# A change to a kernel

A Trainium2 kernel in raw Bass. Each change is traced through the code before it is run; then its result is given, and at the end why.

## The inputs

From the reference program:

~~~python
D_MODEL = 1024
BATCH = 1
SEQ = 256
DEPTH = 1
CHUNK = 64
CONV_WIDTH = 1024
CONV_K = 3
SSM_WIDTH = 512
SSM_GROUP = 16
SSM_GROUPS = SSM_WIDTH // SSM_GROUP
SSM_STATE = 64
DT_MIN = 1e-3
DT_MAX = 1e-1
N_BRANCHES = 2
IN_COLS = 3 * CONV_WIDTH + SSM_WIDTH + N_BRANCHES * D_MODEL
N_EXPERT_GROUPS = 4
EXPERTS_PER_GROUP = 8
N_EXPERTS = N_EXPERT_GROUPS * EXPERTS_PER_GROUP
EXPERT_FF = 512
TOP_K_INNER = 2
EPS = 1e-6
kernel_name = "hybrid_conv_s5_hiermoe_block"
_drawn_inputs = setup_inputs
def setup_inputs(seed: int = 0) -> dict:
    key = jax.random.key(seed)
    ks = jax.random.split(key, 24)
    f32 = jnp.float32
    nrm = lambda k, shape, scale: jax.random.normal(k, shape, f32) * scale
    L_, D = DEPTH, D_MODEL
    G, N, H = SSM_GROUPS, SSM_STATE, SSM_GROUP
    return {
        "x": nrm(ks[0], (BATCH, SEQ, D), 1.0),
        "norm_mix": 1.0 + nrm(ks[1], (L_, D), 0.01),
        "w_in": nrm(ks[2], (L_, D, IN_COLS), D ** -0.5),
        "conv_w": nrm(ks[3], (L_, CONV_K, 1, CONV_WIDTH), CONV_K ** -0.5),
        "conv_b": nrm(ks[4], (L_, CONV_WIDTH), 0.01),
        "w_conv_out": nrm(ks[5], (L_, CONV_WIDTH, D), CONV_WIDTH ** -0.5),
        "ssm_a_re": -0.5 + nrm(ks[6], (L_, G, N), 0.01),
        "ssm_a_im": jnp.pi * jnp.arange(N, dtype=f32)[None, None, :] + nrm(ks[7], (L_, G, N), 0.01),
        "ssm_log_dt": jax.random.uniform(ks[8], (L_, G), f32, math.log(DT_MIN), math.log(DT_MAX)),
        "ssm_b_re": nrm(ks[9], (L_, G, N, H), (2 * H) ** -0.5),
        "ssm_b_im": nrm(ks[10], (L_, G, N, H), (2 * H) ** -0.5),
        "ssm_c_re": nrm(ks[11], (L_, G, H, N), (2 * N) ** -0.5),
        "ssm_c_im": nrm(ks[12], (L_, G, H, N), (2 * N) ** -0.5),
        "ssm_d": nrm(ks[13], (L_, SSM_WIDTH), 1.0),
        "w_glu_a": nrm(ks[14], (L_, SSM_WIDTH, D), SSM_WIDTH ** -0.5),
        "w_glu_b": nrm(ks[15], (L_, SSM_WIDTH, D), SSM_WIDTH ** -0.5),
        "gate_bias": nrm(ks[16], (L_, N_BRANCHES, D), 0.01),
        "w_o": nrm(ks[17], (L_, D, D), D ** -0.5),
        "norm_ffn": 1.0 + nrm(ks[18], (L_, D), 0.01),
        "w_route_group": nrm(ks[19], (L_, D, N_EXPERT_GROUPS), D ** -0.5),
        "b_route_group": nrm(ks[20], (L_, N_EXPERT_GROUPS), 0.01),
        "w_route_expert": nrm(ks[21], (L_, D, N_EXPERTS), D ** -0.5),
        "b_route_expert": nrm(ks[22], (L_, N_EXPERTS), 0.01),
        "w_gate": nrm(jax.random.fold_in(ks[23], 0), (L_, N_EXPERTS, D, EXPERT_FF), D ** -0.5),
        "w_up": nrm(jax.random.fold_in(ks[23], 1), (L_, N_EXPERTS, D, EXPERT_FF), D ** -0.5),
        "w_down": nrm(jax.random.fold_in(ks[23], 2), (L_, N_EXPERTS, EXPERT_FF, D), EXPERT_FF ** -0.5),
        "norm_final": 1.0 + nrm(jax.random.fold_in(ks[23], 3), (D,), 0.01),
    }
def setup_inputs(seed=0):
    import zlib
    import numpy as np
    out = dict(_drawn_inputs(seed))
    spreads = {}
    factors = {'conv_b': 3.541,
     'ssm_a_re': 64.0,
     'ssm_log_dt': 16.452,
     'ssm_b_re': 25.32,
     'ssm_b_im': 17.075,
     'ssm_c_im': 12.059,
     'gate_bias': 8.0,
     'norm_ffn': 2.712,
     'b_route_group': 3.612,
     'b_route_expert': 8.0,
     'norm_final': 34.49,
     'ssm_a_im': 4.196,
     'ssm_c_re': 8.0}
    for name, (base, spread) in spreads.items():
        noise = np.random.default_rng([zlib.crc32(name.encode()), seed]).standard_normal(out[name].shape)
        drawn = base * np.exp(spread * noise) if base else spread * noise
        out[name] = __import__('jax').numpy.asarray(drawn.astype(out[name].dtype))
    for name, factor in factors.items():
        out[name] = (out[name] * factor).astype(out[name].dtype)
    return out
~~~

## The kernel

This version passes the check below. Parts that the changes do not touch are left out, as marked.

~~~python
from contextlib import ExitStack
import concourse.bass as bass
from concourse import mybir
D = 1024
T = 256
P = 128
KD = D // P
TB = T // P
SSM = 512
YB = SSM // P
GROUPS, STATE, GH = 32, 64, 16
ST = GROUPS * STATE // P
NEG, EG, NE = 4, 8, 32
FF = 512
KF = FF // P
EPS = 1e-6
UNIT = 4096
RING = 8
MIX_UNITS = 17
SLOTS = 32
PACK = P // SLOTS
PACKS = NE // PACK
PACK_UNITS = 12
BODY_PACKS = 2
BODY_UNITS = BODY_PACKS * PACK_UNITS
BODIES = PACKS // BODY_PACKS
ROUNDS = T // SLOTS
UNSELECTED = 1.0e4
TWO_PI = 6.283185307179586
PI_HI, PI_MID = 6.28125, 0.0019350051879882812
PI_LO = TWO_PI - PI_HI - PI_MID
ROUNDER = 12582912.0
PI_CLAMP = 3.1415925
EULER = 2.718281828459045
MASKED = -1.0e30
R_GMIX, R_CONVW, R_CONVB, R_GATEB, R_SSMD, R_ARE, R_AIM, N_ROWS = 0, 8, 32, 40, 56, 60, 76, 92
EVEN_BANKS, ODD_BANKS = (0, 1, 4, 5), (2, 3, 6, 7)
N_MAIN = 48
S5_LAG = 2
def mixer_schedule():
    order, step = [], 0
    for g in range(N_MAIN):
        order.append(("main", g))
        if g >= 4 and g % 2 == 0 and step < ST + S5_LAG:
            order.append(("s5", step))
            step += 1
    while step < ST + S5_LAG:
        order.append(("s5", step))
        step += 1
    return order
def block_kernel(nc, x_in, norm_mix, w_in, conv_w, conv_b, w_conv_out, a_re, a_im, log_dt, b_re, b_im,
# ... lines 52 to 56 left out
    ALU = mybir.AluOpType
    ACT = mybir.ActivationFunctionType
    AX = mybir.AxisListType
    SCHEDULE = mixer_schedule()
    ctx = ExitStack()
    with ctx:
        def sb(name, shape, dt=f32):
            return ctx.enter_context(nc.sbuf_tensor(name, shape, dt))
        def sem(name):
            return ctx.enter_context(nc.semaphore(name))
# ... lines 67 to 70 left out
        ident = sb("ident", [P, P])
        ones = sb("ones", [P, P])
        s5c = sb("s5c", [P, 16, ST])
        dt_t = sb("dt_t", [P, ST])
        eul = sb("eul", [P, ST])
        par_i = sb("par_i", [P, 1], i32)
        par = sb("par", [P, 2])
        ptmp = sb("ptmp", [P, 2, ST, 8])
        stat = sb("stat", [P, 12])
        halfneg = sb("halfneg", [P, 2])
        wr = sb("wr", [P, KD, NEG + NE])
        br = sb("br", [P, NEG + NE])
        rs = sb("rs", [P, 16, TB])
        iota = sb("iota", [P, NE])
        slot_no = sb("slot_no", [P, SLOTS])
        member = sb("member", [P, TB, NE], bf16)
        upper16 = sb("upper16", [P, P], bf16)
        ones16 = sb("ones16", [P, P], bf16)
        cnt_f = sb("cnt_f", [P, 1])
        most = sb("most", [P, 1], i32)
        def region(name, n):
            flat = sb(name, [P, n])
            def view(at, *shape):
                size = 1
                for d in shape:
                    size *= d
                assert at + size <= n
                names = "abcd"[:len(shape)]
                form = f"p ({' '.join(names)}) -> p {' '.join(names)}"
                return flat[:, at:at + size].rearrange(form, **dict(zip(names, shape)))
            return view
        x_region = region("x_region", UNIT)
        hT = x_region(TB * D, KD, T)
        x_sb = x_region(0, TB, D)
# ... lines 105 to 130 left out
        g_fin = y_region(0, D)
        conv_region = region("conv_region", 8 * T + 8)
        xs = conv_region(0, 2, T)
        v_sb = conv_region(2 * T, 2, T + 2)
        ct = conv_region(4 * T + 4, 2, T)
        gate = conv_region(6 * T + 4, 2, T)
        rt = conv_region(0, TB, 12, NE)
        sel = conv_region(768, TB, PACK, SLOTS)
        wsel = conv_region(1024, TB, PACK, SLOTS)
        wselT = conv_region(1280, TB, P)
        weight = conv_region(1536, TB, NE)
        rank = conv_region(1600, TB, NE)
        s5_region = region("s5_region", UNIT)
        BT = s5_region(0, YB, 2, P)
        CT = s5_region(1024, 2, YB, P)
# ... lines 146 to 152 left out
        bank = [ctx.enter_context(nc.psum_tensor(f"bank{i}", [P, 512], f32)) for i in range(8)]
# ... lines 154 to 176 left out
        hT_act = sem("hT_act")
        hT_dve = sem("hT_dve")
# ... lines 179 to 212 left out
        wo_psum = sem("wo_psum")
        x2_ready = sem("x2_ready")
        xg_dve = sem("xg_dve")
        xg_pool = sem("xg_pool")
        h2_ready = sem("h2_ready")
        h2T_psum = sem("h2T_psum")
        logits_psum = sem("logits_psum")
        expin_ready = sem("expin_ready")
        exp_ready = sem("exp_ready")
        member_ready = sem("member_ready")
        rank_psum = sem("rank_psum")
        most_ready = sem("most_ready")
        sel_ready = sem("sel_ready")
        wsel_ready = sem("wsel_ready")
# ... lines 227 to 245 left out
        EXTRAS = 3
        order = [(MIX_UNITS + i) % RING for i in range(BODY_UNITS)]
        SLOT_OF = [RING, RING + 1] + order[:RING] + [RING + 2] + order[RING:BODY_UNITS - EXTRAS]
        slots = [(ring[:, i, :], loaded[i]) for i in range(RING)]
        slots += list(zip((extra0, extra1, extra2), extra_in))
        MIX_FILLS = [len(range(i, MIX_UNITS, RING)) for i in range(RING)] + [0] * EXTRAS
        def last_in_slot(v):
            earlier = [w for w in range(v) if SLOT_OF[w] == SLOT_OF[v]]
            later = [w for w in range(BODY_UNITS) if SLOT_OF[w] == SLOT_OF[v]]
            return earlier[-1] if earlier else later[-1] - BODY_UNITS
        def mix_slot(u):
            return ring[:, u % RING, :]
        def mix_loaded(eng, u):
            eng.wait_ge(loaded[u % RING], 16 * (u // RING + 1))
        def w8(u):
            return mix_slot(u).rearrange("p (k n) -> p k n", k=KD)
        def w4(u):
            return mix_slot(u).rearrange("p (k n) -> p k n", k=4)
        U_U, U_XBC, U_CO, U_GA, U_GB, U_GLUB, U_GLUA, U_WO = 0, 1, 7, 9, 11, 13, 14, 15
        def psum_half(i):
            return bank[i // 2][:, (i % 2) * T:(i % 2) * T + T]
        def scaled_half(b, h):
            half = slice(512 * h, 512 * h + 512)
            return (h2[:, b, :, 64 * h:64 * h + 64].rearrange("p k q -> p q k"),
                    x_sb[:, b, half].rearrange("p (q k) -> p q k", k=KD),
                    g_ffn[:, half].rearrange("p (q k) -> p q k", k=KD))
        block = ctx.enter_context(nc.Block())
        @block.sync
        def _(sp):
            def in_cols(c0):
                return w_in[0].rearrange("(k p) n -> p k n", p=P)[:, :, c0:c0 + 512]
# ... lines 277 to 284 left out
            for r, n, src in ((R_GMIX, KD, norm_mix[0]), (R_CONVW, 3 * KD, conv_w[0].rearrange("a b c -> (a b c)")),
                              (R_CONVB, KD, conv_b[0]), (R_GATEB, 2 * KD, gate_bias[0].rearrange("a c -> (a c)")),
                              (R_SSMD, YB, ssm_d[0]), (R_ARE, ST, a_re[0].rearrange("g n -> (g n)")),
                              (R_AIM, ST, a_im[0].rearrange("g n -> (g n)"))):
                sp.dma_start(rows[r:r + n, :], src.rearrange("(r c) -> r c", c=P)).then_inc(rows_in, 16)
            sp.dma_start(logdt_row[:], log_dt[0:1, :]).then_inc(rows_in, 16)
            for u, src in enumerate(sources):
                if u == 1:
                    for i, part in enumerate((b_re, b_im)):
                        sp.dma_start(bld[:, i], part[0].rearrange("(t g) n h -> (g n) t h", g=2)).then_inc(b_in, 16)
                    for i, part in enumerate((c_re, c_im)):
                        sp.dma_start(cld[:, i], part[0].rearrange("(b g) h n -> (g h) b n", g=8)).then_inc(c_in, 16)
                if u == 5:
                    sp.dma_start(wr[:, :, 0:NEG], w_rg[0].rearrange("(p k) n -> p k n", p=P)).then_inc(route_in, 16)
                    sp.dma_start(wr[:, :, NEG:], w_re[0].rearrange("(p k) n -> p k n", p=P)).then_inc(route_in, 16)
                    sp.dma_start(br[:, 0:NEG], b_rg.to_broadcast([P, NEG])).then_inc(route_in, 16)
                    sp.dma_start(br[:, NEG:], b_re_.to_broadcast([P, NE])).then_inc(route_in, 16)
                if u >= RING:
                    sp.wait_ge(units_used, u - RING + 1)
                sp.dma_start(mix_slot(u).rearrange("p (k n) -> p k n", k=src.shape[1]), src).then_inc(loaded[u % RING], 16)
            gate_v = w_gate[0].rearrange("e (p k) n -> p e (k n)", p=P)
            up_v = w_up[0].rearrange("e (p k) n -> p e (k n)", p=P)
            down_v = w_down[0].rearrange("e (p c) n -> p e (c n)", p=P)
            def load_round(bodies_before):
                with sp.Fori(0, BODIES) as it:
                    for v in range(BODY_UNITS):
                        pk, w = v // PACK_UNITS, v % PACK_UNITS
                        dst, landed = slots[SLOT_OF[v]]
                        first = it * (BODY_PACKS * PACK) + pk * PACK
                        last = last_in_slot(v)
                        if SLOT_OF[v] == RING + 2:
                            sp.wait_ge(logits_psum, 1)
                            sp.wait_ge(h2_ready, TB)
                        elif last < 0 and SLOT_OF[v] < RING:
                            sp.wait_ge(units_used, MIX_UNITS - RING + v - 1)
                        sp.wait_ge(expert_units, (bodies_before + it + 1) * BODY_UNITS + (last + 1))
                        if w < 8:
                            view = gate_v if w % 2 == 0 else up_v
                            src = view[:, bass.ds(first, PACK), (w // 2) * 1024:(w // 2 + 1) * 1024]
                        else:
                            src = down_v[:, bass.ds(first, PACK), (w - 8) * D:(w - 7) * D]
                        sp.dma_start(dst.rearrange("p (e n) -> p e n", e=PACK), src).then_inc(landed, 16)
            sp.wait_ge(s_ready, ST)
            sp.wait_ge(q_used, ST)
            load_round(0)
            sp.wait_ge(most_ready, 1)
            most_r = sp.value_load(most[0:1, 0:1], min_val=0, max_val=T)
            with sp.Fori(1, ROUNDS) as rnd:
                with sp.If(most_r > rnd * SLOTS):
                    load_round(rnd * BODIES)
            for b, done in ((1, out_dve), (0, out_act)):
                sp.wait_ge(done, 1)
                sp.dma_start(out[0, b * P:(b + 1) * P, :], x_sb[:, b, :]).then_inc(stored, 16)
            sp.wait_ge(stored, 16 * TB)
        @block.gpsimd
        def _(pool):
            steps = [0]
            def link(ins):
                steps[0] += 1
                ins.then_inc(pool_step, 1)
                pool.wait_ge(pool_step, steps[0])
            nc.gpsimd.memset(halfneg[:], -0.5)
            nc.gpsimd.memset(eul[:], EULER)
            nc.gpsimd.memset(ones[:], 1.0)
            nc.gpsimd.memset(ones16[:], 1.0)
            nc.gpsimd.memset(zb, 0.0)
            nc.gpsimd.memset(v_sb, 0.0)
            nc.gpsimd.memset(lowT[:, 1], 0.0)
            nc.gpsimd.memset(highT[:, 1], 0.0)
            nc.gpsimd.memset(lowT[:, 0], 1.0)
            nc.gpsimd.memset(highT[:, 0], 1.0)
            link(nc.gpsimd.memset(ident[:], 0.0))
            nc.gpsimd.affine_select(out=ident[:], in_=ident[:], compare_op=ALU.not_equal, fill=1.0, base=0,
# ... lines 358 to 362 left out
            nc.gpsimd.iota(slot_no[:], pattern=[[1, SLOTS]], base=0, channel_multiplier=0,
                           allow_small_or_imprecise_dtypes=True).then_inc(slots_moved, 1)
            nc.gpsimd.iota(par_i[:], pattern=[[0, 1]], base=0, channel_multiplier=1).then_inc(consts, 1)
            pool.wait_ge(meansq, 1)
            nc.gpsimd.tensor_tensor(stat[:, 4:6], stat[:, 2:4], halfneg[:], ALU.pow).then_inc(rstd, 1)
            pool.wait_ge(cols_ready, 2)
            nc.gpsimd.tensor_tensor(dt_t[:], eul[:], s5c[:, 0, :], ALU.pow).then_inc(dt_ready, 1)
            pool.wait_ge(expo_ready, 1)
            nc.gpsimd.tensor_tensor(s5c[:, 2, :], eul[:], s5c[:, 1, :], ALU.pow).then_inc(rho_ready, 1)
            pool.wait_ge(powers_ready, 1)
            def rotations(b):
                if b >= 2:
                    pool.wait_ge(rot_used, b - 1)
                lo = [lowT[:, i, 4 * b:4 * b + 4, :].unsqueeze(2).to_broadcast([P, 4, 16, 16]) for i in range(2)]
                hi = [highT[:, i, 4 * b:4 * b + 4, :].unsqueeze(3).to_broadcast([P, 4, 16, 16]) for i in range(2)]
                o = [rot[:, b % 2, i].rearrange("p t (h l) -> p t h l", l=16) for i in range(2)]
                tmp = rtmp.rearrange("p t (h l) -> p t h l", l=16)
                nc.gpsimd.tensor_tensor(o[0], lo[0], hi[0], ALU.mult)
                link(nc.gpsimd.tensor_tensor(tmp, lo[1], hi[1], ALU.mult))
                link(nc.gpsimd.tensor_tensor(o[0], o[0], tmp, ALU.subtract))
                nc.gpsimd.tensor_tensor(o[1], lo[0], hi[1], ALU.mult)
                link(nc.gpsimd.tensor_tensor(tmp, lo[1], hi[0], ALU.mult))
                nc.gpsimd.tensor_tensor(o[1], o[1], tmp, ALU.add).then_inc(rot_ready, 1)
                pool.wait_ge(rot_ready, b + 1)
            def state_sums(t):
                s, sp = s_sb[:, t % 4], sprod[:, t % 2]
                pool.wait_ge(q_ready, t + 1)
                nc.gpsimd.tensor_tensor(s[:, 0, :], s[:, 0, :], sp[:, 1, :], ALU.subtract)
                nc.gpsimd.tensor_tensor(s[:, 1, :], s[:, 1, :], sp[:, 0, :], ALU.add).then_inc(s_ready, 1)
            rotations(0)
            rotations(1)
            for t in range(ST):
                state_sums(t)
                if t % 4 == 3 and t // 4 + 2 < YB:
                    rotations(t // 4 + 2)
            pool.wait_ge(ffn_in, 16)
            for b in range(TB):
                pool.wait_ge(x2_ready, 2 * b + 1)
                nc.gpsimd.tensor_tensor(*scaled_half(b, 0), ALU.mult).then_inc(xg_pool, 1)
            for n in range(2):
                pool.wait_ge(meansq, 2 + n)
                nc.gpsimd.tensor_tensor(stat[:, 4:6], stat[:, 2:4], halfneg[:], ALU.pow).then_inc(rstd, 1)
        @block.scalar
        def _(act):
            steps = [0]
            def link(ins):
                steps[0] += 1
                ins.then_inc(act_step, 1)
                act.wait_ge(act_step, steps[0])
            for b in range(TB):
                act.dma_start(x_sb[:, b, :], x_in[0, b * P:(b + 1) * P, :]).then_inc(x_in_s[b], 16)
            for b in range(TB):
                act.wait_ge(x_in_s[b], 16)
                if b:
                    act.wait_ge(sumsq, b)
                nc.scalar.activation(hT[:, 0:4, :].rearrange("p k t -> p (k t)"), x_sb[:, b, :], ACT.Square, accum_out=stat[:, b:b + 1]).then_inc(sumsq, 1)
            act.wait_ge(cols_psum, 1)
            nc.scalar.activation(cols[:, 0:N_ROWS], bank[0][:, 0:N_ROWS], ACT.Copy).then_inc(cols_ready, 1)
# ... lines 421 to 425 left out
            for k in EVEN_BANKS:
                act.wait_ge(hT_psum, k - k % 2 + 2)
                nc.scalar.activation(hT[:, k, :], psum_half(8 + k), ACT.Copy,
                                     scale=cols[:, R_GMIX + k:R_GMIX + k + 1]).then_inc(hT_act, 1)
            act.wait_ge(angle_ready, 1)
            nc.scalar.activation(s5c[:, 5, :], s5c[:, 4, :], ACT.Sin)
# ... lines 432 to 463 left out
            def s5(t):
                if t >= 6 and (t - 6) % 4 == 0:
                    gelu((t - 6) // 4)
                if t == ST + S5_LAG - 1:
                    gelu(YB - 1)
            def gelu(b):
                act.wait_ge(ypre_ready, b + 1)
                nc.scalar.activation(yT[:, b, :], yT[:, b, :], ACT.Gelu_apprx_tanh).then_inc(y_ready, 1)
# ... lines 472 to 475 left out
            for b in range(TB):
                act.dma_start(x_sb[:, b, :], x_in[0, b * P:(b + 1) * P, :]).then_inc(x_in_s[b], 16)
            act.dma_start(g_ffn, norm_ffn.to_broadcast([P, D])).then_inc(ffn_in, 16)
            act.wait_ge(ga_used, KD)
            for n in range(KD):
# ... lines 481 to 484 left out
            act.wait_ge(glu_psum, 2 * KD)
            act.dma_start(g_fin, norm_final.unsqueeze(0).to_broadcast([P, D])).then_inc(fin_in, 16)
            for b in range(TB):
                act.wait_ge(x2_ready, 2 * (b + 1))
                act.wait_ge(sumsq, 2 + b)
                nc.scalar.activation(y_sb, x_sb[:, b, :], ACT.Square, accum_out=stat[:, b:b + 1]).then_inc(sumsq, 1)
            for k in EVEN_BANKS:
                act.wait_ge(h2T_psum, k - k % 2 + 2)
                nc.scalar.activation(hT[:, k, :], psum_half(8 + k), ACT.Copy).then_inc(hT_act, 1)
            act.wait_ge(h2T_psum, KD)
            act.wait_ge(rstd, 2)
            for b in range(TB):
                nc.scalar.activation(h2[:, b], h2[:, b], ACT.Copy, scale=stat[:, 4 + b:5 + b]).then_inc(h2_ready, 1)
            for n in range(2):
# ... lines 499 to 501 left out
                else:
                    ins = nc.scalar.activation(rs[:, 9, :], rs[:, 8, :], ACT.Exp)
                ins.then_inc(exp_ready, 1)
            def experts(rnd):
                with act.Fori(0, BODIES) as it:
                    for pk in range(BODY_PACKS):
                        done = rnd * PACKS + it * BODY_PACKS + (pk + 1)
                        act.wait_ge(gather_psum, done * 2 - 1)
                        nc.scalar.activation(xT[:, 0:4, :], bank[6][:].rearrange("p (k s) -> p k s", k=4),
                                             ACT.Copy).then_inc(xT_act, 1)
                        act.wait_ge(wselT_psum, done)
                        nc.scalar.activation(wselT, bank[5][:, 0:TB * P].rearrange("p (b t) -> p b t", b=TB),
                                             ACT.Copy).then_inc(wselT_ready, 1)
                        act.wait_ge(up_psum, done)
                        nc.scalar.activation(silu, bank[4][:], ACT.Silu).then_inc(silu_ready, 1)
                        act.wait_ge(actT_psum, done)
                        nc.scalar.activation(actT, bank[4][:].rearrange("p (c s) -> p c s", c=KF),
                                             ACT.Copy).then_inc(actT_ready, 1)
                        act.wait_ge(down_psum, done)
                        nc.scalar.activation(y_sb[:, 0:512], bank[6][:], ACT.Copy).then_inc(y_act, 1)
            experts(0)
            act.wait_ge(most_ready, 1)
            most_r = act.value_load(most[0:1, 0:1], min_val=0, max_val=T)
            with act.Fori(1, ROUNDS) as rnd:
                with act.If(most_r > rnd * SLOTS):
                    experts(rnd)
            act.wait_ge(moe_psum, 1)
            for b in range(TB):
                for h in range(2):
                    i = 2 * b + h
                    if b == 1:
                        act.wait_ge(fg_ready, h + 1)
# ... lines 534 to 536 left out
            act.wait_ge(fg_ready, 4)
            nc.scalar.activation(x_sb[:, 0, :], x_sb[:, 0, :], ACT.Copy, scale=stat[:, 4:5]).then_inc(out_act, 1)
        @block.vector
        def _(dve):
            steps = [0]
            def link(ins):
                steps[0] += 1
                ins.then_inc(dve_step, 1)
                dve.wait_ge(dve_step, steps[0])
            V = nc.vector
            def mean_square():
                V.tensor_scalar(stat[:, 2:4], stat[:, 0:2], 1.0 / D, EPS, ALU.mult, ALU.add).then_inc(meansq, 1)
# ... lines 549 to 551 left out
            for b in range(TB):
                V.tensor_scalar(xn[:, b, :], x_sb[:, b, :], stat[:, 4 + b:5 + b], None, ALU.mult).then_inc(xn_ready, 1)
            dve.wait_ge(cols_ready, 2)
            dve.wait_ge(dt_ready, 1)
            are, aim = cols[:, R_ARE:R_ARE + ST], cols[:, R_AIM:R_AIM + ST]
            def c(i):
                return s5c[:, i, :]
# ... lines 559 to 562 left out
            for part in (PI_HI, PI_MID, PI_LO):
                link(V.scalar_tensor_tensor(c(3), c(7), -part, c(3), ALU.mult, ALU.add))
            V.tensor_scalar(c(4), c(3), PI_CLAMP, -PI_CLAMP, ALU.min, ALU.max).then_inc(angle_ready, 1)
            for k in ODD_BANKS:
                dve.wait_ge(hT_psum, k - k % 2 + 2)
                V.tensor_scalar(hT[:, k, :], psum_half(8 + k), cols[:, R_GMIX + k:R_GMIX + k + 1], None, ALU.mult)\
                    .then_inc(hT_dve, 1)
            dve.wait_ge(consts, 2)
            link(V.tensor_scalar(par_i[:], par_i[:], 4, 1, ALU.logical_shift_right, ALU.bitwise_and))
# ... lines 572 to 609 left out
            def power(i, k, tbl):
                return tbl[:, i, :, k:k + 1]
# ... lines 612 to 646 left out
            def conv(j):
                s = j % 2
                w = [cols[:, R_CONVW + KD * i + j:R_CONVW + KD * i + j + 1] for i in range(3)]
                dve.wait_ge(xs_ready, j + 1)
                dve.wait_ge(xbc_psum, 3 * j + 3)
                link(V.tensor_tensor(v_sb[:, s, 2:T + 2], bank[2 * s + 1][:, T:2 * T], xs[:, s, :], ALU.mult))
                link(V.tensor_scalar(ct[:, 0, :], v_sb[:, s, 2:T + 2], w[2], cols[:, R_CONVB + j:R_CONVB + j + 1],
                                     ALU.mult, ALU.add))
                link(V.scalar_tensor_tensor(ct[:, 1, :], v_sb[:, s, 1:T + 1], w[1], ct[:, 0, :], ALU.mult, ALU.add))
                link(V.scalar_tensor_tensor(ct[:, 0, :], v_sb[:, s, 0:T], w[0], ct[:, 1, :], ALU.mult, ALU.add))
                V.tensor_tensor(z_sb[:, j, :], bank[2 * s + 1][:, 0:T], ct[:, 0, :], ALU.mult).then_inc(z_ready, 1)
                dve.wait_ge(z_ready, j + 1)
# ... lines 659 to 686 left out
            def y_pre(b):
                dve.wait_ge(q_used, 4 * b + 4)
                V.scalar_tensor_tensor(yT[:, b, :], uT[:, b, :], cols[:, R_SSMD + b:R_SSMD + b + 1],
                                       bank[6 + b % 2][:, 0:T], ALU.mult, ALU.add).then_inc(ypre_ready, 1)
            def main(g):
                if g < 24 and g % 3 == 2:
                    conv(g // 3)
                elif 32 <= g < 40:
                    n = g - 32
                    dve.wait_ge(ga_ready, n + 1)
                    V.tensor_tensor(mixed[:, n, :], mixed[:, n, :], gate[:, n % 2, :], ALU.mult).then_inc(ga_used, 1)
            def s5(t):
                if t < ST:
                    s5_step(t)
                if t >= 6 and (t - 6) % 4 == 0:
                    y_pre((t - 6) // 4)
                if t == ST + S5_LAG - 1:
                    y_pre(YB - 1)
# ... lines 705 to 716 left out
            for b in range(TB):
                dve.wait_ge(x_in_s[b], 32)
                for h in range(2):
                    xs_h = x_sb[:, b, 512 * h:512 * h + 512]
                    dve.wait_ge(wo_psum, 2 * b + h + 1)
                    V.tensor_tensor(xs_h, bank[4 + 2 * b + h][:], xs_h, ALU.add).then_inc(x2_ready, 1)
                dve.wait_ge(x2_ready, 2 * b + 2)
                V.tensor_tensor(*scaled_half(b, 1), ALU.mult).then_inc(xg_dve, 1)
            dve.wait_ge(sumsq, 4)
            mean_square()
            for k in ODD_BANKS:
                dve.wait_ge(h2T_psum, k - k % 2 + 2)
                V.tensor_copy(hT[:, k, :], psum_half(8 + k)).then_inc(hT_dve, 1)
            def per_token(ap, n):
                return ap.unsqueeze(2).to_broadcast([P, TB, n])
            def over_tokens(ap, n):
                return ap.unsqueeze(1).to_broadcast([P, TB, n])
            def rcol(i, n=NE):
                return rt[:, :, i, 0:n]
            def first_match(hot, values, best, n, tmp):
                link(V.tensor_tensor(tmp, values, per_token(best, n), ALU.is_equal))
                link(V.scalar_tensor_tensor(tmp, tmp, -64.0, over_tokens(iota[:, 0:n], n), ALU.mult, ALU.add))
                link(V.tensor_reduce(rs[:, 15, :], tmp, AX.X, ALU.min))
                link(V.tensor_tensor(hot, tmp, per_token(rs[:, 15, :], n), ALU.is_equal))
            dve.wait_ge(logits_psum, 1)
            dve.wait_ge(route_in, 64)
            logits = bank[4][:, 0:TB * (NEG + NE)].rearrange("p (b n) -> p b n", b=TB)
            dve.wait_ge(rstd, 2)
            for b in range(TB):
                r = stat[:, 4 + b:5 + b]
                V.scalar_tensor_tensor(rt[:, b, 2, 0:NEG], logits[:, b, 0:NEG], r, br[:, 0:NEG], ALU.mult, ALU.add)
                ins = V.scalar_tensor_tensor(rt[:, b, 3, :], logits[:, b, NEG:], r, br[:, NEG:], ALU.mult, ALU.add)
            link(ins)
            link(V.tensor_reduce(rs[:, 0, :], rcol(2, NEG), AX.X, ALU.max))
            V.tensor_tensor(rcol(0, NEG), rcol(2, NEG), per_token(rs[:, 0, :], NEG), ALU.subtract).then_inc(expin_ready, 1)
            first_match(rcol(4, NEG), rcol(2, NEG), rs[:, 0, :], NEG, rcol(5, NEG))
            link(V.tensor_scalar(rcol(5, NEG), rcol(4, NEG), -MASKED, MASKED, ALU.mult, ALU.add))
# ... lines 754 to 757 left out
            link(ins)
            link(V.tensor_reduce(rs[:, 1, :], rcol(6), AX.X, ALU.max))
            first_match(rcol(7), rcol(6), rs[:, 1, :], NE, rcol(9))
            link(V.scalar_tensor_tensor(rcol(6), rcol(7), 3.0 * MASKED, rcol(6), ALU.mult, ALU.add))
            link(V.tensor_reduce(rs[:, 2, :], rcol(6), AX.X, ALU.max))
            V.tensor_tensor(rs[:, 8, :], rs[:, 2, :], rs[:, 1, :], ALU.subtract).then_inc(expin_ready, 1)
            first_match(rcol(8), rcol(6), rs[:, 2, :], NE, rcol(9))
            V.tensor_tensor(member[:], rcol(7), rcol(8), ALU.add).then_inc(member_ready, 1)
            dve.wait_ge(exp_ready, 2)
            V.tensor_scalar(rs[:, 10, :], rs[:, 9, :], 1.0, None, ALU.add)
            link(V.tensor_reduce(rs[:, 11, :], rcol(1, NEG), AX.X, ALU.add))
            link(V.tensor_tensor(rs[:, 12, :], rs[:, 10, :], rs[:, 11, :], ALU.mult))
            link(V.reciprocal(rs[:, 13, :], rs[:, 12, :]))
            link(V.tensor_tensor(rs[:, 14, :], rs[:, 13, :], rs[:, 9, :], ALU.mult))
            V.tensor_tensor(rcol(9), rcol(7), per_token(rs[:, 13, :], NE), ALU.mult)
            link(V.tensor_tensor(rcol(10), rcol(8), per_token(rs[:, 14, :], NE), ALU.mult))
            V.tensor_tensor(weight, rcol(9), rcol(10), ALU.add)
            link(V.tensor_scalar(rcol(11), member[:], -UNSELECTED, UNSELECTED, ALU.mult, ALU.add))
            dve.wait_ge(rank_psum, 1)
            link(V.tensor_tensor(rank, rcol(11), bank[5][:, 0:2 * NE].rearrange("p (b n) -> p b n", b=TB), ALU.add))
            link(V.tensor_reduce(cnt_f[:], bank[5][:, 2 * NE:3 * NE], AX.X, ALU.max))
            V.tensor_copy(most[:], cnt_f[:]).then_inc(most_ready, 1)
            def experts(rnd):
                with dve.Fori(0, BODIES) as it:
                    for pk in range(BODY_PACKS):
                        done = rnd * PACKS + it * BODY_PACKS + (pk + 1)
                        first = it * (BODY_PACKS * PACK) + pk * PACK
                        shape = [P, TB, PACK, SLOTS]
                        dve.wait_ge(slots_moved, rnd + 1)
                        V.tensor_tensor(sel, slot_no[:].unsqueeze(1).unsqueeze(1).to_broadcast(shape),
                                        rank[:, :, bass.ds(first, PACK)].unsqueeze(3).to_broadcast(shape),
                                        ALU.is_equal).then_inc(sel_ready, 1)
                        dve.wait_ge(sel_ready, done)
                        V.tensor_tensor(wsel, sel,
                                        weight[:, :, bass.ds(first, PACK)].unsqueeze(3).to_broadcast(shape),
                                        ALU.mult).then_inc(wsel_ready, 1)
                        dve.wait_ge(gather_psum, done * 2)
                        V.tensor_copy(xT[:, 4:8, :], bank[7][:].rearrange("p (k s) -> p k s", k=4)).then_inc(xT_dve, 1)
                        dve.wait_ge(silu_ready, done)
                        dve.wait_ge(up_psum, done)
                        V.tensor_tensor(act_sb.rearrange("p c q -> p q c"),
                                        silu.rearrange("p (q c) -> p q c", c=KF),
                                        bank[5][:].rearrange("p (q c) -> p q c", c=KF), ALU.mult).then_inc(act_ready, 1)
                        dve.wait_ge(down_psum, done)
                        V.tensor_copy(y_sb[:, 512:D], bank[7][:]).then_inc(y_dve, 1)
                V.tensor_scalar(slot_no[:], slot_no[:], float(SLOTS), None, ALU.add).then_inc(slots_moved, 1)
            experts(0)
            dve.wait_ge(most_ready, 1)
            most_r = dve.value_load(most[0:1, 0:1], min_val=0, max_val=T)
            with dve.Fori(1, ROUNDS) as rnd:
                with dve.If(most_r > rnd * SLOTS):
                    experts(rnd)
            dve.wait_ge(moe_psum, 1)
            dve.wait_ge(fin_in, 16)
            for n, (b, h) in enumerate(((1, 0), (1, 1), (0, 0), (0, 1))):
                if b == 0:
                    dve.wait_ge(sumsq, 4 + h + 1)
                half = slice(512 * h, 512 * h + 512)
                V.tensor_tensor(x_sb[:, b, half], bank[2 * b + h][:], g_fin[:, half], ALU.mult).then_inc(fg_ready, 1)
            dve.wait_ge(sumsq, 8)
            link(V.tensor_tensor(stat[:, 0:2], stat[:, 6:10:2], stat[:, 7:11:2], ALU.add))
            mean_square()
            dve.wait_ge(rstd, 3)
            V.tensor_scalar(x_sb[:, 1, :], x_sb[:, 1, :], stat[:, 5:6], None, ALU.mult).then_inc(out_dve, 1)
        @block.tensor
        def _(pe):
            pe.sem_inc(expert_units, BODY_UNITS)
            MM = nc.tensor.matmul
            pe.wait_ge(consts, 1)
            pe.wait_ge(rows_in, 16 * 8)
            nc.tensor.transpose(bank[0][:, 0:N_ROWS], rows[:], ident[0:N_ROWS, 0:N_ROWS])
            MM(bank[0][:, 128:128 + GROUPS], ones[0:1, :], logdt_row[:], start=True, stop=True).then_inc(cols_psum, 1)
            for b in range(TB):
                pe.wait_ge(xn_ready, b + 1)
# ... lines 832 to 835 left out
            owed = [0]
            def project(dst, w, n, rhs, done, kn=KD, arrives=None):
                for k in range(kn):
                    if arrives is not None:
                        pe.wait_ge(arrives, k + 1)
                    ins = MM(dst, w[:, k, n * P:(n + 1) * P], rhs[:, k, :], start=k == 0, stop=k == kn - 1)
                    if k == 0 and owed[0]:
                        ins.then_inc(units_used, owed[0])
                        owed[0] = 0
                return ins.then_inc(done, 1)
            mix_loaded(pe, U_U)
            for i, k in enumerate(EVEN_BANKS + ODD_BANKS):
                pe.wait_ge(*((hT_act, i + 1) if i < 4 else (hT_dve, i - 3)))
                ins = MM(psum_half(4), w8(U_U)[:, k, 0:P], hT[:, k, :], start=i == 0, stop=i == KD - 1)
            ins.then_inc(u_psum, 1)
# ... lines 851 to 865 left out
            def main(g):
# ... lines 867 to 887 left out
                elif g < 40:
                    n = g - 32
                    pe.wait_ge(*((ya_ready, n + 5) if n < 4 else (ga_ready, n - 3)))
                    mix_loaded(pe, U_GA + n // 4)
                    project(bank[n % 4][:, 0:T], w8(U_GA + n // 4), n % 4, hT, ga_psum)
                else:
                    n = g - 40
                    pe.wait_ge(*((ga_ready, n + 5) if n < 4 else (gb_ready, n - 3)))
                    mix_loaded(pe, U_GB + n // 4)
                    project(bank[n % 4][:, 0:T], w8(U_GB + n // 4), n % 4, hT, gb_psum)
# ... lines 898 to 931 left out
            def project_out(k):
                pe.wait_ge(mixed_ready, k + 1)
                mix_loaded(pe, U_WO + k // 4)
                for b in range(TB):
                    for h in range(2):
                        ins = MM(bank[4 + 2 * b + h][:], mixed[:, k, b * P:(b + 1) * P],
                                 w4(U_WO + k // 4)[:, k % 4, 512 * h:512 * h + 512], start=k == 0, stop=k == KD - 1)
                        if k == KD - 1:
                            ins.then_inc(wo_psum, 1)
# ... lines 941 to 950 left out
                    pe.sem_inc(units_used, 3)
                if n >= 1:
                    project_out(n - 1)
            project_out(KD - 1)
            pe.wait_ge(wo_psum, 2 * TB)
            pe.sem_inc(units_used, 1)
            for b in range(TB):
                for h in range(2):
                    pe.wait_ge(x2_ready, 2 * b + h + 1)
                    MM(bank[2 * b + h][:], ident[:], x_sb[:, b, 512 * h:512 * h + 512], start=True, stop=True)
            for b in range(TB):
                pe.wait_ge(xg_pool, b + 1)
                pe.wait_ge(xg_dve, b + 1)
                for k in range(KD):
                    ins = nc.tensor.transpose(psum_half(8 + k)[:, b * P:(b + 1) * P], h2[:, b, k, :], ident[:])
                    if b == TB - 1:
                        ins.then_inc(h2T_psum, 1)
            pe.wait_ge(hT_act, KD)
            pe.wait_ge(hT_dve, KD)
            pe.wait_ge(route_in, 64)
            for b in range(TB):
                n = NEG + NE
                for k in range(KD):
                    ins = MM(bank[4][:, b * n:(b + 1) * n], hT[:, k, b * P:(b + 1) * P], wr[:, k, :],
                             start=k == 0, stop=k == KD - 1)
            ins.then_inc(logits_psum, 1)
            pe.wait_ge(member_ready, 1)
            MM(bank[5][:, 0:NE], upper16[:], member[:, 0, :], start=True, stop=True)
            MM(bank[5][:, NE:2 * NE], ones16[:], member[:, 0, :], start=True, stop=False)
            MM(bank[5][:, NE:2 * NE], upper16[:], member[:, 1, :], start=False, stop=True)
            MM(bank[5][:, 2 * NE:3 * NE], ones16[:], member[:, 0, :], start=True, stop=False)
            MM(bank[5][:, 2 * NE:3 * NE], ones16[:], member[:, 1, :], start=False, stop=True).then_inc(rank_psum, 1)
            def experts(rnd):
                with pe.Fori(0, BODIES) as it:
                    for pk in range(BODY_PACKS):
                        expert_pack(rnd, it, pk)
            def expert_pack(rnd, it, pk):
                done = rnd * PACKS + it * BODY_PACKS + (pk + 1)
                def unit(w):
                    v = pk * PACK_UNITS + w
                    slot = SLOT_OF[v]
                    dst, landed = slots[slot]
                    fills = (rnd * BODIES + it) * SLOT_OF.count(slot) + (MIX_FILLS[slot] + SLOT_OF[:v + 1].count(slot))
                    pe.wait_ge(landed, fills * 16)
                    return dst.rearrange("p (e n) -> p e n", e=PACK)
# ... lines 996 to 1048 left out
                for b in range(TB):
                    for h in range(2):
                        MM(bank[2 * b + h][:], wselT[:, b, :], y_sb[:, 512 * h:512 * h + 512],
                           start=False, stop=True, skip_group_check=True)
            experts(0)
            pe.wait_ge(most_ready, 1)
            most_r = pe.value_load(most[0:1, 0:1], min_val=0, max_val=T)
            with pe.Fori(1, ROUNDS) as rnd:
                with pe.If(most_r > rnd * SLOTS):
                    experts(rnd)
            MM(bank[4][:, 0:4], ident[:], ident[:, 0:4], start=True, stop=True).then_inc(moe_psum, 1)
_INS = ["x", "norm_mix", "w_in", "conv_w", "conv_b", "w_conv_out", "ssm_a_re", "ssm_a_im", "ssm_log_dt",
        "ssm_b_re", "ssm_b_im", "ssm_c_re", "ssm_c_im", "ssm_d", "w_glu_a", "w_glu_b", "gate_bias", "w_o",
        "norm_ffn", "w_route_group", "b_route_group", "w_route_expert", "b_route_expert", "w_gate", "w_up",
        "w_down", "norm_final"]
def kernel(**inputs):
    import numpy as np
    import concourse.bacc as bacc
    from concourse.bass_utils import run_bass_kernel_spmd
    nc = bacc.Bacc("TRN2", target_bir_lowering=False, num_devices=1, dynamic_dma_scratch_size=1024)
    arrays, args = {}, []
    for name in _INS:
        a = np.ascontiguousarray(inputs[name])
        arrays[f"in_{name}"] = a
        args.append(nc.dram_tensor(f"in_{name}", a.shape, mybir.dt.from_np(a.dtype), kind="ExternalInput").ap())
    args.append(nc.dram_tensor("out_dram", (1, T, D), mybir.dt.float32, kind="ExternalOutput").ap())
# ... lines 1075 to 1078 left out
~~~

## The check

Each version is built for the chip and then run in the instruction-level simulator with its race detector on. The run must end, and the outputs must be finite and agree with the reference within bounds. A version can fail by a data race, a semaphore race, a deadlock, NaN or inf, wrong values, a read of memory that it has not written, or a refusal by the build. The simulator fills memory that was never written with NaN and refuses most reads of bytes that still belong to an earlier tile.

## Change 1, to the kernel above

~~~diff
--- before.py
+++ after.py
@@ -36,6 +36,7 @@
 R_GMIX, R_CONVW, R_CONVB, R_GATEB, R_SSMD, R_ARE, R_AIM, N_ROWS = 0, 8, 32, 40, 56, 60, 76, 92
 EVEN_BANKS, ODD_BANKS = (0, 1, 4, 5), (2, 3, 6, 7)
 N_MAIN = 48
+N_LOGITS = NEG + NE
 S5_LAG = 2
 def mixer_schedule():
     order, step = [], 0
@@ -78,6 +79,7 @@
         ptmp = sb("ptmp", [P, 2, ST, 8])
         stat = sb("stat", [P, 12])
         halfneg = sb("halfneg", [P, 2])
+        minus_one = sb("minus_one", [P, TB])
         wr = sb("wr", [P, KD, NEG + NE])
         br = sb("br", [P, NEG + NE])
         rs = sb("rs", [P, 16, TB])
@@ -135,6 +137,7 @@
         ct = conv_region(4 * T + 4, 2, T)
         gate = conv_region(6 * T + 4, 2, T)
         rt = conv_region(0, TB, 12, NE)
+        lgT = conv_region(768, T)[0:N_LOGITS, :]
         sel = conv_region(768, TB, PACK, SLOTS)
         wsel = conv_region(1024, TB, PACK, SLOTS)
         wselT = conv_region(1280, TB, P)
@@ -216,7 +219,12 @@
         xg_pool = sem("xg_pool")
         h2_ready = sem("h2_ready")
         h2T_psum = sem("h2T_psum")
+        lgT_psum = sem("lgT_psum")
+        lgT_ready = sem("lgT_ready")
         logits_psum = sem("logits_psum")
+        residual_psum = sem("residual_psum")
+        group_sum = sem("group_sum")
+        weight_ready = sem("weight_ready")
         expin_ready = sem("expin_ready")
         exp_ready = sem("exp_ready")
         member_ready = sem("member_ready")
@@ -313,7 +321,7 @@
                         first = it * (BODY_PACKS * PACK) + pk * PACK
                         last = last_in_slot(v)
                         if SLOT_OF[v] == RING + 2:
-                            sp.wait_ge(logits_psum, 1)
+                            sp.wait_ge(residual_psum, 1)
                             sp.wait_ge(h2_ready, TB)
                         elif last < 0 and SLOT_OF[v] < RING:
                             sp.wait_ge(units_used, MIX_UNITS - RING + v - 1)
@@ -329,9 +337,10 @@
             load_round(0)
             sp.wait_ge(most_ready, 1)
             most_r = sp.value_load(most[0:1, 0:1], min_val=0, max_val=T)
-            with sp.Fori(1, ROUNDS) as rnd:
-                with sp.If(most_r > rnd * SLOTS):
-                    load_round(rnd * BODIES)
+            with sp.If(most_r > SLOTS):
+                with sp.Fori(1, ROUNDS) as rnd:
+                    with sp.If(most_r > rnd * SLOTS):
+                        load_round(rnd * BODIES)
             for b, done in ((1, out_dve), (0, out_act)):
                 sp.wait_ge(done, 1)
                 sp.dma_start(out[0, b * P:(b + 1) * P, :], x_sb[:, b, :]).then_inc(stored, 16)
@@ -344,6 +353,7 @@
                 ins.then_inc(pool_step, 1)
                 pool.wait_ge(pool_step, steps[0])
             nc.gpsimd.memset(halfneg[:], -0.5)
+            nc.gpsimd.memset(minus_one[:], -1.0)
             nc.gpsimd.memset(eul[:], EULER)
             nc.gpsimd.memset(ones[:], 1.0)
             nc.gpsimd.memset(ones16[:], 1.0)
@@ -395,11 +405,24 @@
                 state_sums(t)
                 if t % 4 == 3 and t // 4 + 2 < YB:
                     rotations(t // 4 + 2)
+            def route_weights():
+                pool.wait_ge(exp_ready, 2)
+                link(nc.gpsimd.tensor_scalar(rs[:, 10, :], rs[:, 9, :], 1.0, None, ALU.add))
+                pool.wait_ge(group_sum, 1)
+                link(nc.gpsimd.tensor_tensor(rs[:, 12, :], rs[:, 10, :], rs[:, 11, :], ALU.mult))
+                link(nc.gpsimd.tensor_tensor(rs[:, 13, :], rs[:, 12, :], minus_one[:], ALU.pow))
+                link(nc.gpsimd.tensor_tensor(rs[:, 14, :], rs[:, 13, :], rs[:, 9, :], ALU.mult))
+                pool.wait_ge(member_ready, 1)
+                nc.gpsimd.tensor_tensor(rt[:, :, 9, :], rt[:, :, 7, :], rs[:, 13, :].unsqueeze(2).to_broadcast([P, TB, NE]), ALU.mult)
+                link(nc.gpsimd.tensor_tensor(rt[:, :, 10, :], rt[:, :, 8, :], rs[:, 14, :].unsqueeze(2).to_broadcast([P, TB, NE]), ALU.mult))
+                nc.gpsimd.tensor_tensor(weight, rt[:, :, 9, :], rt[:, :, 10, :], ALU.add).then_inc(weight_ready, 1)
             pool.wait_ge(ffn_in, 16)
             for b in range(TB):
                 pool.wait_ge(x2_ready, 2 * b + 1)
                 nc.gpsimd.tensor_tensor(*scaled_half(b, 0), ALU.mult).then_inc(xg_pool, 1)
             for n in range(2):
+                if n == 1:
+                    route_weights()
                 pool.wait_ge(meansq, 2 + n)
                 nc.gpsimd.tensor_tensor(stat[:, 4:6], stat[:, 2:4], halfneg[:], ALU.pow).then_inc(rstd, 1)
         @block.scalar
@@ -522,9 +545,10 @@
             experts(0)
             act.wait_ge(most_ready, 1)
             most_r = act.value_load(most[0:1, 0:1], min_val=0, max_val=T)
-            with act.Fori(1, ROUNDS) as rnd:
-                with act.If(most_r > rnd * SLOTS):
-                    experts(rnd)
+            with act.If(most_r > SLOTS):
+                with act.Fori(1, ROUNDS) as rnd:
+                    with act.If(most_r > rnd * SLOTS):
+                        experts(rnd)
             act.wait_ge(moe_psum, 1)
             for b in range(TB):
                 for h in range(2):
@@ -738,9 +762,11 @@
                 link(V.scalar_tensor_tensor(tmp, tmp, -64.0, over_tokens(iota[:, 0:n], n), ALU.mult, ALU.add))
                 link(V.tensor_reduce(rs[:, 15, :], tmp, AX.X, ALU.min))
                 link(V.tensor_tensor(hot, tmp, per_token(rs[:, 15, :], n), ALU.is_equal))
+            dve.wait_ge(lgT_psum, 1)
+            V.tensor_copy(lgT, bank[4][0:N_LOGITS, 0:T]).then_inc(lgT_ready, 1)
             dve.wait_ge(logits_psum, 1)
             dve.wait_ge(route_in, 64)
-            logits = bank[4][:, 0:TB * (NEG + NE)].rearrange("p (b n) -> p b n", b=TB)
+            logits = bank[4][:, T:T + TB * N_LOGITS].rearrange("p (b n) -> p b n", b=TB)
             dve.wait_ge(rstd, 2)
             for b in range(TB):
                 r = stat[:, 4 + b:5 + b]
@@ -763,18 +789,11 @@
             V.tensor_tensor(rs[:, 8, :], rs[:, 2, :], rs[:, 1, :], ALU.subtract).then_inc(expin_ready, 1)
             first_match(rcol(8), rcol(6), rs[:, 2, :], NE, rcol(9))
             V.tensor_tensor(member[:], rcol(7), rcol(8), ALU.add).then_inc(member_ready, 1)
-            dve.wait_ge(exp_ready, 2)
-            V.tensor_scalar(rs[:, 10, :], rs[:, 9, :], 1.0, None, ALU.add)
-            link(V.tensor_reduce(rs[:, 11, :], rcol(1, NEG), AX.X, ALU.add))
-            link(V.tensor_tensor(rs[:, 12, :], rs[:, 10, :], rs[:, 11, :], ALU.mult))
-            link(V.reciprocal(rs[:, 13, :], rs[:, 12, :]))
-            link(V.tensor_tensor(rs[:, 14, :], rs[:, 13, :], rs[:, 9, :], ALU.mult))
-            V.tensor_tensor(rcol(9), rcol(7), per_token(rs[:, 13, :], NE), ALU.mult)
-            link(V.tensor_tensor(rcol(10), rcol(8), per_token(rs[:, 14, :], NE), ALU.mult))
-            V.tensor_tensor(weight, rcol(9), rcol(10), ALU.add)
+            dve.wait_ge(exp_ready, 1)
+            V.tensor_reduce(rs[:, 11, :], rcol(1, NEG), AX.X, ALU.add).then_inc(group_sum, 1)
             link(V.tensor_scalar(rcol(11), member[:], -UNSELECTED, UNSELECTED, ALU.mult, ALU.add))
             dve.wait_ge(rank_psum, 1)
-            link(V.tensor_tensor(rank, rcol(11), bank[5][:, 0:2 * NE].rearrange("p (b n) -> p b n", b=TB), ALU.add))
+            V.tensor_tensor(rank, rcol(11), bank[5][:, 0:2 * NE].rearrange("p (b n) -> p b n", b=TB), ALU.add)
             link(V.tensor_reduce(cnt_f[:], bank[5][:, 2 * NE:3 * NE], AX.X, ALU.max))
             V.tensor_copy(most[:], cnt_f[:]).then_inc(most_ready, 1)
             def experts(rnd):
@@ -788,6 +807,7 @@
                                         rank[:, :, bass.ds(first, PACK)].unsqueeze(3).to_broadcast(shape),
                                         ALU.is_equal).then_inc(sel_ready, 1)
                         dve.wait_ge(sel_ready, done)
+                        dve.wait_ge(weight_ready, 1)
                         V.tensor_tensor(wsel, sel,
                                         weight[:, :, bass.ds(first, PACK)].unsqueeze(3).to_broadcast(shape),
                                         ALU.mult).then_inc(wsel_ready, 1)
@@ -804,9 +824,10 @@
             experts(0)
             dve.wait_ge(most_ready, 1)
             most_r = dve.value_load(most[0:1, 0:1], min_val=0, max_val=T)
-            with dve.Fori(1, ROUNDS) as rnd:
-                with dve.If(most_r > rnd * SLOTS):
-                    experts(rnd)
+            with dve.If(most_r > SLOTS):
+                with dve.Fori(1, ROUNDS) as rnd:
+                    with dve.If(most_r > rnd * SLOTS):
+                        experts(rnd)
             dve.wait_ge(moe_psum, 1)
             dve.wait_ge(fin_in, 16)
             for n, (b, h) in enumerate(((1, 0), (1, 1), (0, 0), (0, 1))):
@@ -954,32 +975,42 @@
             project_out(KD - 1)
             pe.wait_ge(wo_psum, 2 * TB)
             pe.sem_inc(units_used, 1)
-            for b in range(TB):
-                for h in range(2):
-                    pe.wait_ge(x2_ready, 2 * b + h + 1)
-                    MM(bank[2 * b + h][:], ident[:], x_sb[:, b, 512 * h:512 * h + 512], start=True, stop=True)
-            for b in range(TB):
+            def keep_clock(n):
+                for _ in range(n):
+                    MM(bank[7][:, 0:P], ident[:], ident[:], start=True, stop=True)
+            for b in range(TB):
+                pe.wait_ge(x2_ready, 2 * (b + 1))
                 pe.wait_ge(xg_pool, b + 1)
                 pe.wait_ge(xg_dve, b + 1)
                 for k in range(KD):
                     ins = nc.tensor.transpose(psum_half(8 + k)[:, b * P:(b + 1) * P], h2[:, b, k, :], ident[:])
                     if b == TB - 1:
                         ins.then_inc(h2T_psum, 1)
-            pe.wait_ge(hT_act, KD)
-            pe.wait_ge(hT_dve, KD)
             pe.wait_ge(route_in, 64)
-            for b in range(TB):
-                n = NEG + NE
-                for k in range(KD):
-                    ins = MM(bank[4][:, b * n:(b + 1) * n], hT[:, k, b * P:(b + 1) * P], wr[:, k, :],
-                             start=k == 0, stop=k == KD - 1)
-            ins.then_inc(logits_psum, 1)
+            for k in range(KD):
+                pe.wait_ge(*((hT_act, EVEN_BANKS.index(k) + 1) if k in EVEN_BANKS else (hT_dve, ODD_BANKS.index(k) + 1)))
+                if k == 0:
+                    pe.wait_ge(hT_act, 2)
+                ins = MM(bank[4][0:N_LOGITS, 0:T], wr[:, k, :], hT[:, k, :], start=k == 0, stop=k == KD - 1)
+            ins.then_inc(lgT_psum, 1)
+            for b in range(TB):
+                for h in range(2):
+                    ins = MM(bank[2 * b + h][:], ident[:], x_sb[:, b, 512 * h:512 * h + 512], start=True, stop=True)
+                    if (b, h) == (0, 0):
+                        pe.wait_ge(lgT_ready, 1)
+                        for c in range(TB):
+                            ins = nc.tensor.transpose(bank[4][:, T + c * N_LOGITS:T + (c + 1) * N_LOGITS],
+                                                      lgT[:, c * P:(c + 1) * P], ident[0:N_LOGITS, 0:N_LOGITS])
+                        ins.then_inc(logits_psum, 1)
+            ins.then_inc(residual_psum, 1)
+            keep_clock(14)
             pe.wait_ge(member_ready, 1)
             MM(bank[5][:, 0:NE], upper16[:], member[:, 0, :], start=True, stop=True)
             MM(bank[5][:, NE:2 * NE], ones16[:], member[:, 0, :], start=True, stop=False)
             MM(bank[5][:, NE:2 * NE], upper16[:], member[:, 1, :], start=False, stop=True)
             MM(bank[5][:, 2 * NE:3 * NE], ones16[:], member[:, 0, :], start=True, stop=False)
             MM(bank[5][:, 2 * NE:3 * NE], ones16[:], member[:, 1, :], start=False, stop=True).then_inc(rank_psum, 1)
+            keep_clock(7)
             def experts(rnd):
                 with pe.Fori(0, BODIES) as it:
                     for pk in range(BODY_PACKS):
@@ -1053,9 +1084,10 @@
             experts(0)
             pe.wait_ge(most_ready, 1)
             most_r = pe.value_load(most[0:1, 0:1], min_val=0, max_val=T)
-            with pe.Fori(1, ROUNDS) as rnd:
-                with pe.If(most_r > rnd * SLOTS):
-                    experts(rnd)
+            with pe.If(most_r > SLOTS):
+                with pe.Fori(1, ROUNDS) as rnd:
+                    with pe.If(most_r > rnd * SLOTS):
+                        experts(rnd)
             MM(bank[4][:, 0:4], ident[:], ident[:, 0:4], start=True, stop=True).then_inc(moe_psum, 1)
 _INS = ["x", "norm_mix", "w_in", "conv_w", "conv_b", "w_conv_out", "ssm_a_re", "ssm_a_im", "ssm_log_dt",
         "ssm_b_re", "ssm_b_im", "ssm_c_re", "ssm_c_im", "ssm_d", "w_glu_a", "w_glu_b", "gate_bias", "w_o",
~~~

### Trace

1. The diff, hunk by hunk.
- `N_LOGITS` = 36. `minus_one` is [P, 2] fp32, 8 bytes per partition.
- `lgT` is `conv_region` words 768 to 1023, partitions 0 to 35.
- New semaphores: `lgT_psum`, `lgT_ready`, `residual_psum`, `group_sum`, `weight_ready`.
- SP: the wait for slot `RING + 2` moves from `logits_psum` to `residual_psum`.
- Four engines: an outer `If(most_r > SLOTS)` encloses the rounds loop.
- Pool: memset of `minus_one`; `route_weights` writes `rs` 10, 12, 13, 14, `rt` 9 and 10, and `weight`.
- DVE: copies bank 4 to `lgT`, reads logits at column 256 onward, keeps only the group sum, drops the link on `rank`, and waits on `weight_ready`.
- PE: the residual matmuls move after the logits; logits are computed transposed with per-k waits on `hT_act` and `hT_dve`; two transposes bring them back; `keep_clock` writes bank 7.

2. `lgT` storage. `rt` takes 2·12·32 = 768 words, 0 to 767, so `lgT` begins just past it. `sel` starts at 768 too. DVE writes `lgT`, PE reads it in two transposes, and `logits_psum` follows those reads. DVE waits `logits_psum` 1 long before it writes `sel`. The old tenant, `v_sb` at 512 to 1027, is read by DVE's own convolutions, and all of those end in `z_ready` waits. The overlap closes.

3. Slot `RING + 2`. The lines that bind the extra buffers are left out. Whichever of `x_sb` and `hT` is underneath, `residual_psum` sits on the last residual matmul, after the last matmul that reads `hT`; the Trainium skill states that matmuls complete in program order. The `h2_ready` wait remains and covers the ACT square of `x_sb`. This closes for PE and ACT readers.

4. The outer `If`. `most_r > 32` guards a loop whose first trip tests `most_r > 32` and whose last, rnd = 7, tests `most_r > 224`. Where the outer test is false every inner one would be. All four engines test the same value. No semaphore count changes.

5. Pool weights. `rs` 9 is written before `exp_ready` 2 and `rs` 11 before `group_sum` 1. `rt` 7 and 8 are complete when `member_ready` 1 arrives, as is the DVE scratch use of `rcol(9)` in `first_match`. `rs` 10, 12, 13 and 14 are each linked. The unlinked `rt` 9 product precedes the linked `rt` 10 product; each Q7 core reads only partitions it wrote itself, and in its own order. The operands are SBUF only. `minus_one` is set by Pool near the start, with many links since. `pow` with -1 of a positive denominator is finite.

6. Could Pool deadlock? `route_weights` runs at n == 1, after `rstd` has reached 2, which DVE needs for the logits. It waits for `exp_ready` 2, `group_sum` and `member_ready`, none of which needs the third `rstd`. `meansq` 3 comes only at the kernel's end. No cycle.

7. The unlinked `rank`. The next instruction, the `cnt_f` reduce, is linked. DVE is a strict FIFO, and one later DVE instruction with its completion wait stands between the `rank` write and the `sel` read. That closes.

8. Now the PE waits before the logits. For k = 0 the code gives `pe.wait_ge(hT_act, 1)` and then `pe.wait_ge(hT_act, 2)`. What do these counts stand for? `hT_act` is raised at two places on ACT. In the mixer phase, `for k in EVEN_BANKS` with `scale=cols[...]` gives +1 four times, so the count is 4. In the FFN phase, the loop after `h2T_psum` gives +1 four times, for 8. `hT_dve` likewise: four at the `R_GMIX` multiply, four at `V.tensor_copy(hT[:, k, :], ...)`.

9. The removed lines were `pe.wait_ge(hT_act, KD)` and `pe.wait_ge(hT_dve, KD)`, with KD = 8 = 4 + 4, which fits the cumulative count. The new thresholds are:
- k = 0, 1, 4, 5: `hT_act` 1, 2, 3, 4.
- k = 2, 3, 6, 7: `hT_dve` 1, 2, 3, 4.
All had been reached in the mixer phase, where PE itself waited `(hT_act, i + 1)` to 4 and `(hT_dve, i - 3)` to 4 before `u_psum`. No printed line clears either semaphore. Every new wait passes at once.

10. Does another wait order these accesses? Before the k = 0 matmul PE has waited `x2_ready` 4, `xg_pool` 2, `xg_dve` 2 and `route_in` 64. None is raised by the ACT or DVE copies into `hT`. Those copies themselves wait on `h2T_psum`, raised by the b = 1 transposes directly before the matmul. ACT's k = 0 copy needs `h2T_psum` 2, DVE's k = 7 copy needs 8. So the copies run beside or after PE's reads of `hT[:, 0, :]` to `hT[:, 7, :]`, with nothing between them.

11. The same gap in PSUM. The h2 transposes for k = 0 and 1 fill `psum_half(8)` and `psum_half(9)`, both halves of bank 4. The logits matmul writes `bank[4][0:36, 0:256]`, on top of k = 0's transposed data, while ACT reads `psum_half(8)`. The wait `hT_act` 2, meant for both halves of bank 4, is met by mixer increments. The Trainium skill says a TensorE write and a ScalarE access on one bank and quadrant at once is a collision. So both `hT` and bank 4 are touched unordered.

12. The later banks. DVE's `lgT` copy follows its four odd copies in its queue, so PE's wait for `lgT_ready` orders the bank 5 and bank 7 writes after those reads. The `keep_clock` writes to bank 7 close there; what follows inside `expert_pack` is left out. ACT's reads of bank 4 get no such line: `lgT_ready` is raised by DVE alone, so the transposes into columns 256 to 327 of bank 4 are also not ordered after ACT's k = 1 read.

13. Shapes. The matmul gives 36 × 256 in one bank; the transpose of a 36 × 128 block by a 36 × 36 identity gives 128 × 36, and columns 256 to 327 fit in 512. DVE reads `lgT_psum` 1 before copying. Nothing here is refused.

14. Weighing. One fault stands, on every schedule: stale thresholds leave PE's reads of `hT` and writes of bank 4 unordered with the ACT and DVE copies. Wrong logits would follow, but the race detector meets the unordered accesses first. No wait in it can hang, since all are already satisfied, and the increments stay in one engine's order, so a semaphore race is less likely than a data race. The forecast is a data race at the first logits matmul.

Verdict before the run: it fails with a data race (chance of passing: 3 in 100).

### Result

The version failed with a data race.

~~~text
PsumBankConflict: PSUM bank conflict (core 0): PE WRITE(bank6) and the earlier DVE READ(bank6) both use PSUM bank 6, partitions 0-31, and nothing orders them: the earlier instruction is DVE instruction #328 and engine PE is only synchronized with DVE instructions through #327.
Prior Instruction I-1510 : DVE TensorTensor wait:S[wo_psum]>=3 out=[dt.float32@x_region_set+1024:[[4096, 128], [1, 512]]] in=[dt.float32@bank6_set:[[512, 128], [1, 512]], dt.float32@x_region_set+1024:[[4096, 128], [1, 512]]] op=AluOpType.add  update:S[x2_ready]++1
Current Instruction I-2552 :  PE Matmult out=[dt.float32@bank6_set:[[512, 128], [1, 128]]] in=[dt.float32@ident_set:[[128, 128], [1, 128]], dt.float32@h2_region_set+512:[[2048, 128], [1, 128]]] start_tensor_calc=True stop_tensor_calc=True is_transpose=True tile_size=(128, 128) tile_position=(0, 0) 
~~~

## Why change 1 failed

Another version passed the same check. Against the failing version:

~~~diff
--- before.py
+++ after.py
@@ -791,6 +791,7 @@
             V.tensor_tensor(member[:], rcol(7), rcol(8), ALU.add).then_inc(member_ready, 1)
             dve.wait_ge(exp_ready, 1)
             V.tensor_reduce(rs[:, 11, :], rcol(1, NEG), AX.X, ALU.add).then_inc(group_sum, 1)
+            dve.wait_ge(member_ready, 1)
             link(V.tensor_scalar(rcol(11), member[:], -UNSELECTED, UNSELECTED, ALU.mult, ALU.add))
             dve.wait_ge(rank_psum, 1)
             V.tensor_tensor(rank, rcol(11), bank[5][:, 0:2 * NE].rearrange("p (b n) -> p b n", b=TB), ALU.add)
@@ -979,18 +980,20 @@
                 for _ in range(n):
                     MM(bank[7][:, 0:P], ident[:], ident[:], start=True, stop=True)
             for b in range(TB):
-                pe.wait_ge(x2_ready, 2 * (b + 1))
                 pe.wait_ge(xg_pool, b + 1)
                 pe.wait_ge(xg_dve, b + 1)
                 for k in range(KD):
+                    if b == 0 and k % 2 == 0:
+                        pe.wait_ge(x2_ready, k // 2 + 1)
                     ins = nc.tensor.transpose(psum_half(8 + k)[:, b * P:(b + 1) * P], h2[:, b, k, :], ident[:])
                     if b == TB - 1:
                         ins.then_inc(h2T_psum, 1)
             pe.wait_ge(route_in, 64)
             for k in range(KD):
-                pe.wait_ge(*((hT_act, EVEN_BANKS.index(k) + 1) if k in EVEN_BANKS else (hT_dve, ODD_BANKS.index(k) + 1)))
-                if k == 0:
-                    pe.wait_ge(hT_act, 2)
+                if k in EVEN_BANKS:
+                    pe.wait_ge(hT_act, 4 + max(2, EVEN_BANKS.index(k) + 1))
+                else:
+                    pe.wait_ge(hT_dve, 4 + ODD_BANKS.index(k) + 1)
                 ins = MM(bank[4][0:N_LOGITS, 0:T], wr[:, k, :], hT[:, k, :], start=k == 0, stop=k == KD - 1)
             ins.then_inc(lgT_psum, 1)
             for b in range(TB):
~~~

The b = 0 transposes run through banks 4 to 7: `psum_half(8 + k)` puts k = 4 into bank 6, columns 0 to 127. The x2 additions read those same banks: for b = 1, h = 0, `bank[4 + 2 * b + h]` is bank 6, with `wo_psum` at 3 as in I-1510.

The change put `pe.wait_ge(x2_ready, 2 * (b + 1))` before the transposes. At b = 0 that is 2, which covers banks 4 and 5 only. `xg_dve` 1 is raised by the instruction just before the bank 6 addition, which matches "through #327". Nothing holds PE I-2552 behind #328.

Before the change, the residual matmuls stood ahead of all transposes and waited `2 * b + h + 1`, up to 4.

The repair waits `x2_ready` at `k // 2 + 1`: 1, 2, 3, 4 for banks 4, 5, 6, 7. That is a cure. The deciding rule comes from the message and the Trainium skill's PSUM page: two engines on one bank and quadrant must be ordered. A chip would be exposed too, by a collision or by PE overwriting sums not yet added; not run there.

The trace in hindsight. The forecast came through by a different cause. Step 10 noted `x2_ready` 4 before the logits matmul, but the b = 0 transposes have only 2, and no step tested them.

Step 14 is false twice. "One fault stands": the bank 6 race stands as well. "At the first logits matmul": the conflict reported is the earlier transpose, b = 0, k = 4.

The stale thresholds of steps 8 to 11 are real by the code. The passing version adds 4 to each, so it lacks that fault; its own failure was not run.

The trace also missed that the `rcol(11)` read of `member` lost every completion wait after the write; the repair adds `dve.wait_ge(member_ready, 1)`. A report on it alone was not run.

To carry over. When a block of PSUM writes is moved away from in front of another, list the waits that went with it and check, bank by bank, that the first write to each bank still waits for that bank's last reader; do this for the first trip as well as the last.
